# A change to a kernel

A Trainium2 kernel in Tile. Each change is traced through the code before it is run; then its result is given, and at the end why.

## The inputs

From the reference program:

~~~python
D_MODEL = 2048
BATCH = 1
SEQ = 512
DEPTH = 1
CHUNK = 64
PLE_DIM = 256
EPS = 1e-6
A_HEADS = 8
A_HEAD_DIM = 128
A_WIDTH = A_HEADS * A_HEAD_DIM
IDX_HEADS = 16
IDX_DIM = 64
TOPK_MAX = 256
R_HEADS = 8
R_KEY_DIM = 128
R_VAL_DIM = 128
R_WIDTH = R_HEADS * R_VAL_DIM
ROPE_BASE = 10000.0
N_BUCKETS = 32
MAX_DISTANCE = 128
SPLITS = (A_WIDTH, A_WIDTH, A_WIDTH, A_WIDTH,
          IDX_HEADS * IDX_DIM, IDX_DIM, IDX_HEADS,
          R_HEADS * R_KEY_DIM, R_HEADS * R_KEY_DIM,
          R_WIDTH, R_WIDTH,
          D_MODEL, D_MODEL)
IN_WIDTH = int(sum(SPLITS))
SPLIT_POINTS = tuple(int(s) for s in np.cumsum(SPLITS)[:-1])
kernel_name = 'hybrid_dsa_retention_gated_block'
_drawn_inputs = setup_inputs
def setup_inputs(seed: int = 0) -> dict:
    key = jax.random.key(seed)
    ks = jax.random.split(key, 14)
    f32 = jnp.float32
    x = jax.random.normal(ks[0], (BATCH, SEQ, D_MODEL), f32)
    p = jax.random.normal(ks[1], (DEPTH, BATCH, SEQ, PLE_DIM), f32)
    offsets = jax.random.randint(ks[2], (BATCH, 1), 0, 64) * CHUNK
    positions = (offsets + jnp.arange(SEQ)[None, :]).astype(jnp.int32)
    w_in = jax.random.normal(ks[3], (DEPTH, D_MODEL, IN_WIDTH), f32) * D_MODEL ** -0.5
    norm_gain = 1.0 + 0.02 * jax.random.normal(ks[4], (DEPTH, D_MODEL), f32)
    w_a_out = jax.random.normal(ks[5], (DEPTH, A_WIDTH, D_MODEL), f32) * A_WIDTH ** -0.5
    w_b_out = jax.random.normal(ks[6], (DEPTH, R_WIDTH, D_MODEL), f32) * R_WIDTH ** -0.5
    w_o = jax.random.normal(ks[7], (DEPTH, D_MODEL, D_MODEL), f32) * D_MODEL ** -0.5
    ret_gn_gain = 1.0 + 0.02 * jax.random.normal(ks[8], (DEPTH, R_WIDTH), f32)
    w_ple = jax.random.normal(ks[9], (DEPTH, PLE_DIM, D_MODEL), f32) * PLE_DIM ** -0.5
    w_ple_gate = jax.random.normal(ks[10], (DEPTH, D_MODEL, D_MODEL), f32) * D_MODEL ** -0.5
    rel_bias = 0.5 * jax.random.normal(ks[11], (N_BUCKETS, A_HEADS), f32)
    final_gain = 1.0 + 0.02 * jax.random.normal(ks[12], (D_MODEL,), f32)
    return {'x': x, 'p': p, 'positions': positions, 'w_in': w_in, 'norm_gain': norm_gain,
            'w_a_out': w_a_out, 'w_b_out': w_b_out, 'w_o': w_o, 'ret_gn_gain': ret_gn_gain,
            'w_ple': w_ple, 'w_ple_gate': w_ple_gate, 'rel_bias': rel_bias,
            'final_gain': final_gain}
def setup_inputs(seed=0):
    import zlib
    import numpy as np
    out = dict(_drawn_inputs(seed))
    spreads = {}
    factors = {'norm_gain': 4.383, 'ret_gn_gain': 8.0, 'rel_bias': 3.247, 'final_gain': 2.908}
    for name, (base, spread) in spreads.items():
        noise = np.random.default_rng([zlib.crc32(name.encode()), seed]).standard_normal(out[name].shape)
        drawn = base * np.exp(spread * noise) if base else spread * noise
        out[name] = __import__('jax').numpy.asarray(drawn.astype(out[name].dtype))
    for name, factor in factors.items():
        out[name] = (out[name] * factor).astype(out[name].dtype)
    return out
~~~

## The kernel

This version passes the check below. Parts that the changes do not touch are left out, as marked.

~~~python
import collections
import contextlib
import heapq
import math
import concourse.bass as bass
import concourse.tile as tile
from concourse import mybir
from concourse.expressions import RuntimeValue
F32 = mybir.dt.float32
F32R = mybir.dt.float32r
BF = mybir.dt.bfloat16
F16 = mybir.dt.float16
# ... lines 13 to 16 left out
L = 512
# ... lines 18 to 20 left out
NT = L // 128
# ... lines 22 to 33 left out
    fast = False
# ... lines 35 to 39 left out
    fast = True
# ... lines 41 to 53 left out
def block_kernel(tc, flag, cfg, xT, pT, posb, posq, w_in, w_v, w_r0, w_r1, w_ik, w_a, w_b, w_o, w_ple, w_gate,
# ... lines 55 to 57 left out
    fast = cfg.fast
    un_x, un_a, un_m, un_r, un_p = (1.0 / (cfg.w * v) for v in (cfg.x, cfg.a, cfg.m, cfg.r, cfg.p))
    with contextlib.ExitStack() as ctx:
        cp = ctx.enter_context(tc.tile_pool(name="consts", bufs=1))
        up = ctx.enter_context(tc.tile_pool(name="slots", bufs=cfg.u_bufs))
# ... lines 63 to 76 left out
        def P(name):
            return pp.tile([128, L], F32, name=name, tag="p")
# ... lines 79 to 83 left out
        def tok(t):
            return slice(128 * t, 128 * t + 128)
# ... lines 86 to 91 left out
        columns = [0]
        def column(n=1):
            c = slice(columns[0], columns[0] + n)
# ... lines 95 to 115 left out
        state = {"raw": 0, "split": 0, "rate": BG_RATE, "hold": False, "owed": False, "banks": False, "turn": False}
        in_raws, in_big, added = set(), set(), set()
        def raw(src, k0, nk, cols, plus=None):
            raws.append((src, k0, nk, cols, plus))
            return len(raws) - 1
        def block(src, chunks, cols=128):
            ids, k0 = [], 0
            for nk in chunks:
                ids.append(len(units))
                units.append((raw(src, k0, nk, cols), None, nk, cols))
                k0 += nk
            return ids
        def block_pair(s1, s2):
# ... lines 129 to 132 left out
            for r, plus in ((t, b11), (w11, b12), (w21, None), (w22, None), (t, w21), (t, None), (w11, None)):
                units.append((r, plus, 8, 128))
            return list(range(first, first + 7))
        def block_wide_pair(s1, s2):
# ... lines 137 to 142 left out
            for r, plus in ((t, (s1, 0)), (w11, None), (w21, None), (w22, None), (t, (s1, 8)), (t, None), (s, None)):
                units.extend((r[n], plus and (plus[0], plus[1] + k), 2, 512) for n, k in enumerate(ks))
# ... lines 145 to 147 left out
        def add_block(r, b):
            src, k0 = b
            _, _, nk, cols, _ = raws[r]
# ... lines 151 to 201 left out
        todo = collections.deque()
# ... lines 203 to 211 left out
        def step():
# ... lines 213 to 215 left out
            f = todo.popleft() if todo else None
# ... lines 217 to 222 left out
        def drain():
            while todo or soon:
# ... lines 225 to 227 left out
        def gemms(jobs, ahead=None, order=None, each=None, apart=0):
            pss = [P(j[4]) for j in jobs]
# ... lines 230 to 232 left out
            for s in order:
                if s < apart:
# ... lines 235 to 237 left out
                    for term in range(3):
                        for ps, seq, (_, w, parts, c, _) in zip(pss, seqs, jobs):
# ... lines 240 to 245 left out
                for ps, seq, (_, w, parts, c, _) in zip(pss, seqs, jobs):
# ... lines 247 to 259 left out
            return pss
        ALL = slice(0, L)
        def gemm(ids, parts, name, c=ALL, order=None, each=None):
            return gemms([(ids, slice(0, 128), parts, c, name)], order=order, each=each)[0]
        LO, HI = slice(0, 256), slice(256, 512)
        PRODUCTS = ("s3", "a11", "a12", "s4", "s2", "a22", "s1")
        RUNS = [(n, part) for part, ns in enumerate(((0, 1), (0, 1), (2, 3), (2, 3, 4), (4, 5), (5, 6), (6,)))
                for n in ns]
        RUNS = [(n, part % 2) for n, part in RUNS]
        SPLIT_AT = {0: 3, 2: 4, 3: 4, 4: 5, 7: 6, 8: 7, 10: 8, 12: 9}
        LOAD_AT = (0, 2, 4, 6, 8, 10, 12)
        def gemm_pair(ids, X, done, late=False, turned=False):
            p, v, q, r = (P("ps_" + n) for n in ("p", "v", "q", "r"))
# ... lines 273 to 307 left out
            banks = (v, p, q, r, p, v, p)
            runs = [(n, part, range(8)) for n, part in RUNS]
            if late:
                runs[0:4] = [(n, part, ks) for ks in (range(7), (7,)) for n, part, _ in runs[0:4]]
            ended = [0] * 7
            count = 0
            for at, (n, part, ks) in enumerate(runs):
                at = max(at - 4, 0) if late else at
                i, o = ids[n], banks[n]
# ... lines 317 to 320 left out
                if waiting and state["banks"] and 4 <= at <= 9:
# ... lines 322 to 324 left out
                for k in ks:
# ... lines 326 to 328 left out
                    for j, (co, src) in enumerate(moving):
# ... lines 330 to 336 left out
        def combos(lo, hi, name, keep=None, by=1.0, checked=False):
# ... lines 338 to 348 left out
            def sums(k):
# ... lines 350 to 355 left out
            def one(k, i):
# ... lines 357 to 359 left out
                elif i == 1:
                    sums(k)
# ... lines 362 to 400 left out
        u_rv = [block(w, (2,) * 8, n) for w, n in zip((w_r0, w_r1), RV)]
        u_av = block_wide_pair(w_v[0], w_v[1])
        u_r, u_g = [], []
        for h in range(NH):
            u_r.append(block_pair(col(RQ, h), col(RK, h)))
            for n in (2 * h, 2 * h + 1):
                g, m = ((GB, 2 * n), (GA, 2 * n - 16))[n >= 8]
                u_g.append(block_pair(col(g, m), col(g, m + 1)))
# ... lines 409 to 432 left out
        for k in range(KT):
            if k in (1, 2, 3, 4, 5, 7, 9, 11, 13, 15):
                load_to(state["raw"] + 1)
            if k < 10:
                t = U("xk")
                sp.dma_start(t, xT[:, k, :])
                xs.append(t)
# ... lines 440 to 461 left out
        ps_w = P("ps_warm")
# ... lines 463 to 465 left out
        def x_split(k):
# ... lines 467 to 470 left out
            hparts.append((h, l))
        def rstd_nat(name, ts=range(NT)):
            ps = P("ps_ms")
            for t in ts:
                pe.matmul(ps[:, t:t + 1], acc[0][:, tok(t)], ones[:, 0:1], start=True, stop=True)
            r = cp.tile([128, NT], F32, name=name)
            c = slice(ts[0], ts[-1] + 1)
# ... lines 478 to 480 left out
        def bcast(r, name, ts=range(NT)):
            ps = P("ps_bc")
            n = slice(ts[0], ts[-1] + 1)
# ... lines 484 to 486 left out
            for t in ts:
                for i, v in enumerate((rh, rl)):
                    pe.matmul(ps[:, tok(t)], v[:, t:t + 1].to_broadcast([128, 128]), identr, start=(i == 0), stop=(i == 1))
            o = U(name)
            c = slice(128 * ts[0], 128 * ts[-1] + 128)
# ... lines 492 to 503 left out
        for k in range(2, KT):
            todo.append(lambda k=k: x_split(k))
            if k == 2:
                todo.extend([None] * 3)
            else:
                todo.extend([None, None if k % 2 else lambda k=k: rms_acc(xs[k // 2 - 2], k // 2 - 2)] + [None] * (k < 6))
        for k in range(6, KT):
            todo.extend([lambda k=k: rms_acc(xs[k], k), None])
        ps_ikw, *ps_iqs = gemms([(u_ik, slice(0, 128), hparts, ALL, "ps_ikw")]
                                 + [(u_ik, slice(a, a + 128), hparts, slice(128, L), "ps_iq") for a in (128, 256, 384)], 2, apart=1)
        def iq_split(ps):
            if fast:
# ... lines 516 to 519 left out
                for l, h, o, i in ((ta, ta, slice(64, 128), slice(0, 64)), (tz, tz, slice(0, 64), slice(64, 128))):
# ... lines 521 to 530 left out
        R = {}
        kraw = U("kraw")
        act.activation(kraw, ps_ikw, AF.Copy, scale=un_x)
        ix = [iq_split(ps) for ps in ps_iqs[0:2]] + [[]]
        later(12, lambda i=ix[2]: i.extend(iq_split(ps_iqs[2])))
        def f_sum():
            dve.tensor_add(acc[0], acc[0], acc[1])
        def f_rnat():
            R["nat"] = rstd_nat("r_nat")
            acc[0] = acc[1] = None
            r2w = cp.tile([128, NT], F32, name="r2w")
            dve.tensor_mul(r2w, R["nat"], R["nat"])
            dve.tensor_scalar(r2w, r2w, 2.0 ** -5, None, op0=OP.mult)
            R["r2w"] = r2w
            if fast:
                R["natx"] = cp.tile([128, NT], F32, name="natx")
                dve.tensor_scalar(R["natx"], R["nat"], un_x, None, op0=OP.mult)
                rms = column(NT)
                dve.reciprocal(rms, R["nat"])
                dve.tensor_scalar(rms, rms, 64.0, None, op0=OP.mult)
                dve.tensor_scalar(column(NT), R["nat"], 4.0, None, op0=OP.mult)
                dve.tensor_copy(column(KT), ng)
                dve.tensor_scalar(gn, gn, cfg.a, None, op0=OP.mult)
            else:
                R["natx"] = R["nat"]
        wq = cp.tile([128, NT, 16], F32, name="wq")
        def f_keys1():
            ps = P("ps_kn")
            for t in range(NT):
                pe.transpose(ps[:, tok(t)], kraw[:, tok(t)], ident)
# ... lines 561 to 563 left out
            for t in range(NT):
                c = slice(128 * t, 128 * t + 64)
                dve.tensor_scalar(kn[:, c], ps[:, c], R["nat"][:, t:t + 1], None, op0=OP.mult)
                dve.tensor_scalar(wq[:, t, :], ps[:, 128 * t + 64:128 * t + 80], R["r2w"][:, t:t + 1], None,
# ... lines 568 to 570 left out
            R["pkn"] = ps
# ... lines 572 to 574 left out
            R["k"] = kn, kmv, krs
        def f_keys2():
            kn, kmv, krs = R["k"]
            kd = U("kd")
            for t in range(NT):
                c = slice(128 * t, 128 * t + 64)
# ... lines 581 to 583 left out
            R["kd"] = kd
        def f_values():
            v = U("rvx")
            for t in range(NT):
                act.activation(v[:, 48 * t:48 * t + 48], R["pkn"][:, 128 * t + 80:128 * t + 128], AF.Copy,
                               scale=R["nat"][:, t:t + 1])
# ... lines 590 to 595 left out
        def f_keys3():
            ps = P("ps_kT")
            for t in range(NT):
                pe.transpose(ps[:, tok(t)], R["kd"][:, tok(t)], ident)
            if fast:
                ikh, ikl = pair(U("ik"))
                act.activation(ikh, ps, AF.Copy, scale=INDEX_K)
                low_part(ikl, ps, ikh, INDEX_K, True)
            else:
                ikh = U("ikh", F32R)
                ikl = U("ikl", F32R)
                act.activation(ikh, ps, AF.Copy)
                dve.tensor_sub(ikl, ps, ikh.bitcast(F32))
            R["ik"] = ikh, ikl
        relf = U("relf")
        thr = cp.tile([128, 128], F32, name="thr")
        d2 = cp.tile([128, 2, 32], F16, name="d2")
        d_back = cp.tile([128, 1], F32, name="d_back")
        def f_bcast():
            R["b"] = bcast(R["nat"], "r_b")[0]
        def f_pos():
            rel_i = U("rel_i", I32)
            pool.tensor_tensor(rel_i, pos_i, pos_i[:, 0:1].to_broadcast([128, L]), op=OP.subtract)
            dve.tensor_copy(relf, rel_i)
            pool.tensor_tensor(posq_i, posq_i, pos_i[:, 0:1].to_broadcast([128, 128]), op=OP.subtract)
            dve.tensor_copy(thr, posq_i)
            dve.tensor_scalar(thr, thr, tb[:, 64:65], -1.0, op0=OP.add, op1=OP.mult)
            dl = R["dl"] = cp.tile([128, 32], F32, name="dl")
            dve.scalar_tensor_tensor(dl, tb[:, 32:64], tb[:, 65:66], tb[:, 0:32], op0=OP.mult, op1=OP.add)
            da = U("da")[:, 0:32]
            dve.scalar_tensor_tensor(da, dl, -1.0, dl, op0=OP.mult, op1=OP.max)
            d8 = R["d8"] = S("d8", 8)
            dve.max(d8, da)
        def f_table1():
            R["pd"] = P("ps_d")
            pe.matmul(R["pd"][:, 0:128], R["d8"][:, 0:1].to_broadcast([128, 128]), ident, start=True, stop=True)
        def f_table2():
            d8, dl = R["d8"], R["dl"]
            dve.max(d8, R["pd"][:, 0:128])
            e = cp.tile([128, 1], F32, name="d_exp")
            dve.tensor_scalar(e.bitcast(I32), d8[:, 0:1].bitcast(I32), 0x7F800000, None, op0=OP.bitwise_and)
            dve.tensor_scalar(e, e, 2.0 ** -100, None, op0=OP.max)
            up_to = cp.tile([128, 1], F32, name="d_up")
            dve.tensor_scalar(up_to.bitcast(I32), e.bitcast(I32), -1.0, 268.0 * 2 ** 23, op0=OP.mult, op1=OP.add)
            dve.tensor_scalar(d_back.bitcast(I32), e.bitcast(I32), 1.0, (-5.0 if fast else -15.0) * 2 ** 23, op0=OP.mult, op1=OP.add)
            if fast:
                dve.tensor_copy(column(), e)
            dve.tensor_scalar(dl, dl, up_to, None, op0=OP.mult)
            dve.tensor_copy(d2[:, 0, :], dl)
            dve.tensor_sub(dl, dl, d2[:, 0, :])
            dve.tensor_copy(d2[:, 1, :], dl)
        def f_rope1():
            ang = U("ang")
            dve.tensor_copy(ang, pos_i)
            dve.tensor_scalar(ang, ang, invf, None, op0=OP.mult)
            kk = U("kk")
            dve.tensor_scalar(kk, ang, TWO_PI_INV, ROUND, op0=OP.mult, op1=OP.add)
            dve.tensor_scalar(kk, kk, ROUND, None, op0=OP.subtract)
            R["ang"], R["kk"] = ang, kk
        def f_turns(i):
            ang = R["ang"]
            for c in (PI_A, PI_B, PI_C, PI_D)[2 * i:2 * i + 2]:
                dve.scalar_tensor_tensor(ang, R["kk"], -c, ang, op0=OP.mult, op1=OP.add)
            if i:
                dve.tensor_scalar(ang, ang, PI_CLAMP, -PI_CLAMP, op0=OP.min, op1=OP.max)
        def f_rope2():
            ang = R["ang"]
            st = U("st")
            act.activation(st, ang, AF.Sin)
            dve.scalar_tensor_tensor(ang, ang, -1.0, ang, op0=OP.mult, op1=OP.max)
            ct = U("ct")
            act.activation(ct, ang, AF.Sin, scale=-1.0, bias=halfpi)
            dve.tensor_scalar(st[0:64, :], st[0:64, :], -un_x, None, op0=OP.mult)
            if fast:
                dve.tensor_scalar(st[64:128, :], st[64:128, :], un_x, None, op0=OP.mult)
                dve.tensor_scalar(ct, ct, un_x, None, op0=OP.mult)
            R["ct"], R["st"] = ct, st
        rd = dp.tile([2, NT, 128, L], F32, name="rd")
        act.activation(identr, ident, AF.Copy)
        N3 = [None] * 3
        todo.extend(N3 * 2 + [f_sum] + N3 * 3 + [f_rnat] + N3 * 3 + [f_bcast, None, f_keys1] + N3 * 3 + [f_keys2] + N3 * 2 + [f_keys3] + N3 + [f_values] + N3)
        later(80, f_pos)
        later(88, f_table1)
        later(92, f_table2)
        later(96, f_rope1)
# ... lines 681 to 693 stand in the diff
                R["isc"] = B("isc")
            a = R["isc"][:, IOFF[t]:IOFF[t] + ln]
            if n == 0:
# ... lines 697 to 705 stand in the diff
        x_away = [(n, k) for k in range(cfg.x_away) for n in PRODUCTS[4:]]
        hd = dp.tile([len(x_away), 128, L], F32, name="hd") if x_away else None
        x_at = {nk: hd[i] for i, nk in enumerate(x_away)}
        xn = {}
        def xn_load(k):
            for i in (k, k + 8):
                xn[i] = U("xn")
                sp.dma_start(xn[i], xT[:, i, :])
        def xn_norm(k):
            for i in (k, k + 8):
                dve.scalar_tensor_tensor(xn[i], xn[i], ng[:, i:i + 1], R["b"], op0=OP.mult, op1=OP.mult)
        Xh, h_step = combos(lambda k: xn[k], lambda k: xn[k + 8], "h", lambda n, k: x_at.get((n, k)))
        def x_steps(k):
            load = [lambda: xn_load(k + 1)] if k < 7 else []
            return load + [lambda: xn_norm(k)] + [lambda i=i: h_step(k, i) for i in range(X_STEPS)]
        for m in range(3):
            index_tile(m, ix[m])
        for m in range(3, 8):
            ix = iq_split(gemm(u_iq[m], hparts, "ps_iq", slice(128, L)))
            index_tile(m, ix)
        mneg = cp.tile([128, 1280], BF, name="mneg")
        def f_masks():
            for t in range(1, NT):
                o = IOFF[t] + 128 * t + 64
                dve.memset(R["isc"][0:64, o:o + 64], -3.2e38)
            dve.memset(mneg[:, 0:128], 0.0)
            dve.memset(mneg[0:64, 64:128], NEG)
        todo.append(f_masks)
        state["rate"] = BG_RATES[0]
        def topk_round(t, last):
            a = R["isc"][:, IOFF[t]:IOFF[t] + 128 * (t + 1)]
            m8 = S("m8", 8)
            dve.max(m8, a)
            dve.match_replace(out=a, in_to_replace=m8, in_values=a, imm_value=-3.39e38)
            if last:
                dve.tensor_scalar(mneg[:, TOFF[t]:TOFF[t] + 128 * (t + 1)], a, -3.3e38, NEG,
                                  op0=OP.is_gt, op1=OP.mult)
        scr = dp.tile([NH, 128, 1280], F32, name="scr")
        bias_e = {}
        def bias_mask(b, i, big):
            t, gs = b
            ln = 128 * (t + 1)
            per = 1024 // ln
            if i == 0:
                if big:
                    t2 = bp.tile([128, 2560], F16, name="mk", tag="b")
                    bias_e[b] = [t2[:, 0:1024], t2[:, 1024:2048]]
                else:
                    bias_e[b] = []
            if i % per == 0 and not big:
                bias_e[b].append(up.tile([128, 1024], F16, name="mk2", tag="u"))
            q = 4 * gs[i // 4] + i % 4
            act.activation(bias_e[b][i // per][:, ln * (i % per):ln * (i % per + 1)], relf[:, :ln], AF.Sign,
                           bias=thr[:, q:q + 1])
        def bias_mm(b):
            t, gs = b
            ln = 128 * (t + 1)
            mk = bias_e.pop(b)
            per = 1024 // ln
            ps = P("ps_bias")
            for n in range(len(gs)):
                for i in range(2):
                    for j in range(4):
                        m = 4 * n + j
                        pe.matmul(ps[32 * j:32 * j + 32, ln * n:ln * n + ln], d2[:, i, :], mk[m // per][:, ln * (m % per):ln * (m % per + 1)],
                                  start=(i == 0), stop=(i == 1), tile_position=(0, 32 * j))
            return ps
        def bias_out(b, ps):
            t, gs = b
            ln = 128 * (t + 1)
            e = U("bev")
            act.activation(e[:, :ln * len(gs)], ps[:, :ln * len(gs)], AF.Copy, scale=d_back)
            for n, g in enumerate(gs):
                dst = bass.AP(tensor=scr.tensor, offset=scr.offset + 16 * (g % 8) * 1280 + TOFF[t],
                              ap=[[1280, 16], [128 * 1280, NH], [1, ln]])
                later(14 + 4 * n, lambda dst=dst, n=n: pool.dma_start(out=dst, in_=e[:, ln * n:ln * n + ln]))
        def bias_banks(banks):
            for b, ps in [(b, bias_mm(b)) for b in banks]:
                bias_out(b, ps)
        def topk_halves(r, t):
            a = R["isc"][:, IOFF[t]:IOFF[t] + 128 * (t + 1)]
            m8 = []
            def largest():
                m8.append(S("m8", 8))
# ... lines 790 to 798 left out
        for r in range(16):
            for t in range(1, NT):
                f = lambda r=r, t=t: topk_round(t, r == 15)
                halves[f] = topk_halves(r, t)
                rounds.append(f)
        bg.append(lambda: xn_load(0))
        for k in range(8):
            bg.extend(x_steps(k))
        bg.extend([lambda: None] * 3)
        bg.extend(rounds)
        n_behind = [-len(bg)]
        if not fast:
            bg.append(lambda: state.update(rate=BG_RATES[3]))
        banks = [(t, tuple(range(8 * t + g, 8 * t + g + n))) for t, n in reversed(tuple(enumerate((4, 2, 1, 1))))
                 for g in range(0, 8, n)]
        for n in range(0, len(banks), 4):
            run = banks[n:n + 4]
            bg.extend([lambda b=b, i=i, j=j: bias_mask(b, i, j > 1 and not fast) for j, b in enumerate(run)
                       for i in range(4 * len(b[1]))])
            bg.append(lambda run=run: waiting.append(run))
# ... lines 819 to 835 left out
        def values(ids, n, each=lambda s: None):
            pss = [P("ps_vn") for _ in range(NT)]
            seq = ksteps(ids)
            for s, (i, k) in enumerate(seq):
# ... lines 840 to 844 left out
                for t in range(NT):
                    o = pss[t][:, 0:n]
                    pe.matmul(o, a[:, tok(t)], h[:, k], start=(s == 0), stop=False)
                    pe.matmul(o, a[:, tok(t)], l[:, k], start=False, stop=False)
                    pe.matmul(o, b[:, tok(t)], h[:, k], start=False, stop=(s == KT - 1))
                    step()
                each(s)
            return pss
        def normal(ps, t, n):
            v = U("rv")
            act.activation(v[:, 0:n], ps[:, 0:n], AF.Copy, scale=R["natx"][:, t:t + 1])
# ... lines 856 to 858 left out
        def retention(h):
            hc = slice(128 * (h % 4), 128 * (h % 4) + 128)
# ... lines 861 to 865 left out
            ct, st = R["ct"], R["st"]
# ... lines 867 to 886 left out
            def scores():
                ps = E["ps"] = P("ps_rs")
                for t in range(NT):
                    pe.matmul(ps[:, tok(t)], E[1][:, tok(t)], E[0][:, tok(t)], start=True, stop=True)
            def decay():
                at = E["at"] = U("at")
                dve.tensor_mul(at.rearrange("p (t q) -> p t q", t=NT), E["ps"].rearrange("p (t q) -> p t q", t=NT),
                               dect[:, None, 0:128].to_broadcast([128, NT, 128]))
            def keys(i):
                if i == 0:
                    ps = E["pk"] = P("ps_t")
                    for t in range(3):
                        pe.transpose(ps[:, tok(t)], E[1][:, tok(t)], ident)
# ... lines 900 to 902 left out
            def states(i):
                if i == 0:
                    ps = E["ps"] = P("ps_kv")
                    for t in range(3):
                        pe.matmul(ps[:, tok(t)], E["kn"][:, tok(t)], rv[:, tok(t)], start=True, stop=True)
# ... lines 908 to 910 left out
                else:
                    for t in (1, 2):
                        dve.scalar_tensor_tensor(E["s"][:, tok(t)], E["s"][:, tok(t - 1)], g128, E["ps"][:, tok(t)],
                                                 op0=OP.mult, op1=OP.add)
            def values_out(t):
                if t == 0:
                    E["py"] = P("ps_y")
                    E["st"] = S("gst", 24)
                    E["mv"] = S("gmv", 8)
                o = E["py"][:, tok(t)]
                pe.matmul(o, E["at"][:, tok(t)], rv[:, tok(t)], start=True, stop=(t == 0))
                if t:
                    pe.matmul(o, E["qt"][:, tok(t - 1)], E["s"][:, tok(t - 1)], start=False, stop=True)
            def norm():
                st, mv, py = E["st"], E["mv"], E["py"]
                for t in range(NT):
                    dve.bn_stats(st[:, 6 * t:6 * t + 6], py[:, tok(t)])
# ... lines 928 to 933 left out
            def scale():
                mv, rs = E["mv"], E["rs"]
                yn = U("yn")
                for t in range(NT):
                    dve.tensor_scalar(yn[:, tok(t)], E["py"][:, tok(t)], mv[:, 2 * t:2 * t + 1], rs[:, t:t + 1],
# ... lines 939 to 950 left out
            steps += [(n, lambda i=i: states(i)) for i, n in enumerate((42, 44, 46))]
# ... lines 952 to 961 left out
        for i in range(2):
# ... lines 963 to 967 left out
            for t, ps in enumerate(values(u_rv[i], RV[i], each)):
# ... lines 969 to 997 left out
        def values_pair(ids):
            banks = {}
            E = {}
            def copy(n, b):
                E[n] = [U(n) for _ in range(2)]
                for j in range(2):
                    act.activation(E[n][j], banks[b][j], AF.Copy)
            def out(f, b, n, i, half, at=(0, 0), *rest):
                for j in range(2):
                    later(at[j], lambda j=j: value_out(i, 2 * half + j, f, banks[b][j], E[n][j], *(rest or ((2, 3, 10),))))
            def last():
                copy("e3", "p")
                for f, b, n, half, at in ((dve.tensor_sub, "p", "pv", 1, (2, 6)), (dve.tensor_add, "r", "e3", 0, (10, 16))):
                    for j in range(2):
                        low = LAST_LOWS[2 * half + j] - at[j]
                        later(at[j], lambda f=f, b=b, n=n, half=half, j=j, low=low: value_out(
                            1, 2 * half + j, f, banks[b][j], E[n][j], (6, low, low + 13) if fast else (6, 9, 22), True))
# ... lines 1015 to 1022 left out
            for n, b in enumerate("vpqrpvp"):
                if b not in banks:
                    banks[b] = [P("ps_v" + b) for _ in range(2)]
                seq = ksteps(ids[n])
                for s, (i, k) in enumerate(seq):
# ... lines 1028 to 1033 left out
                    for j in range(2):
                        a, c = x[:, tok(j)], x[:, tok(2 + j)]
                        o = banks[b][j]
# ... lines 1037 to 1051 left out
        def gate_pair(ids, finish):
            if state["banks"]:
# ... lines 1054 to 1070 left out
        if fast:
            while len(bg) > n_behind[0]:
                late_rounds.extend(halves[bg.popleft()])
# ... lines 1074 to 1089 left out
        state["banks"] = True
        for n, u in enumerate(u_rz):
# ... lines 1092 to 1118 left out
        def attention_head(h):
            hc = slice(128 * (h % 4), 128 * (h % 4) + 128)
            E = {}
            mx = S("mx", 4)
            sums = S("sums", 4)
# ... lines 1124 to 1133 left out
            def values_load(i):
                if h % 4 == 0:
# ... lines 1136 to 1138 left out
                    av.append(t)
                    sp.dma_start(t.bitcast(F32) if i < 6 and not fast else t, vd[h // 4, i])
                if fast and i == NT - 1:
                    E["v"] = tuple(zip(*(pair(t) for t in av)))
# ... lines 1143 to 1146 left out
            def logits(t):
                ln = 128 * (t + 1)
                ps = P("ps_l")
                if t or fast:
                    three(ps[:, :ln], E["aqs"], E["aks"], tok(t), slice(0, ln))
                else:
                    pe.matmul(ps[:, :ln], E["aq"][:, tok(t)], E["ak"][:, 0:ln], start=True, stop=True)
                lg = E["bm"][:, TOFF[t]:TOFF[t] + ln]
                dve.tensor_tensor_reduce(out=lg, in0=ps[:, :ln], in1=lg, scale=1.0, scalar=-3e38,
                                         op0=OP.add, op1=OP.max, accum_out=mx[:, t:t + 1])
            def exps():
# ... lines 1158 to 1160 left out
                for t in range(NT):
                    lg = E["bm"][:, TOFF[t]:TOFF[t] + 128 * (t + 1)]
                    act.activation(lg, lg, AF.Exp, bias=nm[:, t:t + 1], scale=by, accum_out=sums[:, t:t + 1])
            def normalize():
                ri = S("ri", 4)
                dve.reciprocal(ri, sums)
# ... lines 1167 to 1169 left out
            def turn(i):
                ps = E["pt", i] = P("ps_pt")
                js = [(0, t) for t in range(4)] if i == 0 else [(1, 1), (1, 2), (1, 3), (3, 3)] if i == 1 \
                    else [(2, 2), (2, 3)]
                for n, (j, t) in enumerate(js):
                    pe.transpose(ps[:, tok(n)], E["bm"][:, TOFF[t] + 128 * j:TOFF[t] + 128 * j + 128], ident)
# ... lines 1176 to 1191 left out
            def low(i):
                n = (512, 384, 256)[i]
                c = slice(JOFF[i], JOFF[i] + n)
# ... lines 1195 to 1203 left out
            def outs(n):
                if n == 0:
                    E["po"] = P("ps_o")
# ... lines 1207 to 1219 left out
            def gate(i):
# ... lines 1221 to 1225 left out
                else:
                    aparts.append(split(E["z"], "a", gain=cfg.a))
            steps = [(-18, loads)] + [(-5, lambda: parts("aq")), (-4, lambda: parts("ak"))] * (not fast) + [(1, mask)]
            steps += [(2 * i, lambda i=i: values_load(i)) for i in range(NT if fast else 7)]
            steps += [(n, lambda t=t: logits(t)) for t, n in enumerate((6, 7, 8, 9))]
            steps += [(10, exps), (13, normalize), (15, lambda: gate(0))]
            steps += [(19, lambda i=i: turn(i)) for i in range(3)]
            steps += [(n, lambda i=i: high(i)) for i, n in enumerate((20, 20, 21))]
            steps += [(n, lambda i=i: low(i)) for i, n in enumerate((21, 21, 22))]
            steps += [(n, lambda i=i: outs(i)) for i, n in enumerate((25, 25, 27, 27))]
# ... lines 1236 to 1238 left out
        def b_load(h):
            t = U("bk")
            sp.dma_start(t, bd[h])
            later(25, lambda: bparts.append(split(t, "b", 1, gn[:, h:h + 1])))
        for n in range(NH // 2):
            if n == NH // 2 - 1:
                while bg or waiting:
                    bg.popleft()() if bg else bias_banks(waiting.popleft())
                todo.extend([late_round] * len(late_rounds))
# ... lines 1248 to 1253 left out
        def gate_load(m):
            if m < 16:
                gates.append(U("sg"))
# ... lines 1257 to 1272 left out
        for m in PAIRED:
# ... lines 1274 to 1281 left out
            if m >= 8:
                todo.extend([lambda k=m - 8, i=i: x_step(k, i) for i in (1, 0, 2, 3)])
# ... lines 1284 to 1288 left out
        for m in range(8):
# ... lines 1290 to 1303 left out
            if m == 7:
                todo.extend([None] * 24)
                for k in range(2):
                    t = U("pk")
                    sp.dma_start(t, pT[:, k, :])
                    todo.append(lambda t=t: pparts.append(split(t, "p", 1, gain=cfg.p)))
                todo.extend([None] * 20)
            gemm_pair(u_d[m], Xm, done, late=(m == 0))
        R_ORDER = [k + 8 * i for i in range(2) for k in range(7)] + [7, 15]
        todo.extend([lambda k=k: r_split(k) for k in R_ORDER])
# ... lines 1314 to 1316 left out
        for n, k in enumerate(SUM_ORDER):
            for i, at in ((0, 0), (2, 2), (3, 5)):
                later(18 + 8 * n + at, lambda k=k, i=i: r_sums(k, i))
        for m in range(MF):
# ... lines 1321 to 1325 left out
            ps = P("ps_pw")
# ... lines 1327 to 1337 left out
        A, C3 = slice(0, 384), slice(384, 512)
        ypair = {}
        BOTH = slice(0, 2 * L)
# ... lines 1341 to 1352 left out
        def finish_pair(n, s):
# ... lines 1354 to 1369 left out
            def sums():
# ... lines 1371 to 1376 left out
            for i, f in zip(at, (mul, own, add, squares, lambda: gains(0), lambda: gains(1), sums)):
# ... lines 1378 to 1401 left out
        for n, u in enumerate(u_ep):
# ... lines 1403 to 1423 left out
        def b_rms():
            ps = P("ps_mb")
            pe.matmul(ps[:, 0:1], acc[0][:, C3], ones[:, 0:1], start=True, stop=True)
            dve.tensor_scalar(r3[:, 2:3], ps[:, 0:1], 1.0 / D, EPS, op0=OP.mult, op1=OP.add)
        def turn_r():
            ps = P("ps_rn")
            for j in range(4):
                pe.transpose(ps[:, tok(j)], (rt if fast else ys)[MF + j][:, C3], ident)
            act.activation(rn, ps, AF.Copy)
        N2 = [None] * 2
        todo.extend(N2 + [lambda k=k: p_load(k) for k in range(2)])
        for m in range(6):
            todo.extend([lambda m=m: y_load(m)] + N2)
        todo.extend([None] * 6 + [b_sum])
        for m in (6, 8, 10):
            todo.extend(N2 + [lambda m=m: y_load(m)])
        todo.extend([lambda j=j: residual(MF + j) for j in range(4)])
        todo.extend([None] * 4 + [b_rms, None, None, turn_r])
        def wide(ids, parts, pss, ms, natural):
            seq = ksteps(ids)
            for s, (i, k) in enumerate(seq):
# ... lines 1445 to 1451 left out
                for ps, j in zip(pss, ms):
# ... lines 1453 to 1456 left out
                    else:
                        pe.matmul(ps[:, A], h[:, k, tok(j)], a, start=first, stop=False)
                        pe.matmul(ps[:, A], h[:, k, tok(j)], b, start=False, stop=False)
                        pe.matmul(ps[:, A], l[:, k, tok(j)], a, start=False, stop=last)
# ... lines 1461 to 1481 left out
        def judge2():
            F["pe"] = [P("ps_e") for _ in range(2)]
            for ps, c in zip(F["pe"], (slice(0, L), slice(L, STATS))):
# ... lines 1485 to 1494 left out
        pgs = [P("ps_pg") for _ in range(4)]
# ... lines 1496 to 1498 left out
        sg = [U("sg") for _ in range(4)]
        for j in range(4):
            act.activation(sg[j][:, A], pgs[j][:, A], AF.Sigmoid, scale=un_r)
        def sq_add(j):
            dve.tensor_add(acc[0][:, A], acc[0][:, A], sg[j][:, A])
        for j in range(4):
            pw = P("ps_pw")
            wide(u_t[1], pparts, [pw], [j], False)
            y = ys[MF + j]
            mul_scaled(sg[j][:, A], pw[:, A], sg[j][:, A], un_p)
            (pool if j == 1 else dve).tensor_add(y[:, A], (rt[MF + j] if fast else y)[:, A], sg[j][:, A])
            act.activation(sg[j][:, A], y[:, A], AF.Square)
            if j == 1:
                sq_add(0)
            if j == 2 and fast:
                judge2()
        for j in range(1, 4):
            sq_add(j)
        for j in range(4):
            y = ys[MF + j]
            act.activation(y[:, A], y[:, A], AF.Copy, scale=fg[:, MF + j:MF + j + 1])
        if fast:
            registers = nc.alloc_registers("flag")
            later(15, lambda: load_flag(ET.DVE, ET.Activation, ET.Pool, ET.SP))
        todo.extend([None] * 6 + [a_rms, judge3 if fast else None, None, a_bc])
        todo.extend([lambda m=m: (a_out(m), a_out(m + 1)) for m in range(0, 16, 2)])
        pg, pw = P("ps_tg"), [P("ps_tw") for _ in range(2)]
        wide(u_t[0], rparts, [pg], [0], True)
        s = U("sg")
        act.activation(s, pg, AF.Sigmoid, scale=un_r)
        act.activation(wact[:, 0:1], ones[:, 0:1], AF.Sqrt)
        seq = ksteps(u_t[1])
        split_to(len(units))
        for c, o in zip((LO, HI), pw):
            for n, (i, k) in enumerate(seq):
                h, l = loaded[i]
                a, b = pparts[n][0][:, C3], pparts[n][1][:, C3]
                pe.matmul(o[:, LO], a, h[:, k, c], start=(n == 0), stop=False)
                pe.matmul(o[:, LO], a, l[:, k, c], start=False, stop=False)
                pe.matmul(o[:, LO], b, h[:, k, c], start=False, stop=(n == 1))
                step()
        drain()
        pns = [P("ps_yn") for _ in range(MF // 4)]
        for m in range(MF):
            pe.transpose(pns[m // 4][:, tok(m % 4)], ys[m][:, C3], ident)
        if fast:
            load_flag(ET.PE)
        sq = U("sq")
        for i, c in enumerate((LO, HI)):
            mul_scaled(s[:, c], pw[i][:, LO], s[:, c], un_p)
            dve.tensor_add(s[:, c], s[:, c], rn[:, c])
            act.activation(sq[:, c], s[:, c], AF.Square, accum_out=r3[:, i:i + 1])
        e = r3[:, 2:3]
        dve.scalar_tensor_tensor(e, r3[:, 0:1], 1.0 / D, e, op0=OP.mult, op1=OP.add)
        rms, rl = cp.tile([128, 1], F32, name="rms"), cp.tile([128, 1], F32, name="rl")
        act.activation(rms, r3[:, 1:2], AF.Sqrt, scale=1.0 / D, bias=e)
        sf = U("sf")
        dve.tensor_mul(sf, s, fgn)
        dve.reciprocal(rl, rms)
        for c in (LO, HI):
            act.activation(sf[:, c], sf[:, c], AF.Copy, scale=rl)
        sp.dma_start(out_b[:, MF * 128:], sf)
        for q in range(MF // 4):
            o = U("yo")
            if q == 1:
                act.activation(o, pns[q], AF.Copy, scale=rl)
            else:
                dve.tensor_scalar(o, pns[q], rl, None, op0=OP.mult)
            (sp, act, act)[q].dma_start(out_b[:, L * q:L * q + L], o)
        if fast:
            return RuntimeValue.of_register_unchecked(registers, min_val=0, max_val=1)
RV = 480, 496
MF = 12
ME = 4
DONE_AT = (1, 2, 3, 6, 7, 8, 9), (3, 5, 8, 25, 31, 34, 36), (3, 5, 8, 18, 20, 21, 23)
SUM_ORDER = (0, 1, 2, 3, 5, 6, 7, 4)
IN_RAWS = 2
AHEAD = 3
LOADS = 5
BG_RATE = 4
BG_RATES = (2, 5, 40, 7, 6)
ADD_LAG = 24
X_BACK = (4, 6, 8, 10, 12, 14, 22, 24, 26, 28, 30, 32)
# ... lines 1582 to 1587 stand in the diff
ROUNDS_AT = 19, 44
ROUNDS_IN_HEAD = 15, 44, 106, 106
QK_LOW = 5, 9
THR = [None, -90, -63, -45, -31, -22, -15, -11, -7, -6, -5, -4, -3, -2, -1, 0,
       1, 2, 3, 4, 5, 6, 7, 8, 12, 16, 23, 32, 46, 64, 91]
ROW = [15, 14, 13, 12, 11, 10, 9, 8, 7, 6, 5, 4, 3, 2, 1, 0,
       17, 18, 19, 20, 21, 22, 23, 24, 25, 26, 27, 28, 29, 30, 31]
def _layout(x, p, positions, w_in, norm_gain, w_a_out, w_b_out, w_o, ret_gn_gain,
            w_ple, w_ple_gate, rel_bias, final_gain):
    import numpy as np
    f32 = np.float32
    def tiles(w, c=128):
        k, n = w.shape
        return np.ascontiguousarray(w.reshape(k // 128, 128, n // c, c).transpose(2, 1, 0, 3))
    def chans(v):
        return v.reshape(-1, 128).T
    w = np.asarray(w_in)[0]
    o = {}
    o["xT"] = np.ascontiguousarray(np.asarray(x)[0].T.reshape(KT, 128, L).transpose(1, 0, 2))
    o["pT"] = np.ascontiguousarray(np.asarray(p)[0, 0].T.reshape(2, 128, L).transpose(1, 0, 2))
    pos = np.asarray(positions)[0]
    o["posb"] = np.ascontiguousarray(np.broadcast_to(pos[None, :], (128, L)))
    o["posq"] = np.ascontiguousarray(np.repeat(pos.reshape(128, 4).T, 32, axis=0))
    o["w_in"] = np.concatenate([tiles(w[:, a:b]) for a, b in
                                ((0, 2048), (3072, 5120), (5200, 7248), (8272, 13392))])
    o["w_v"] = tiles(w[:, 2048:3072], 512)
    rv = w[:, 7248:8272].reshape(D, 2, 512)
    for i in range(2):
        o[f"w_r{i}"] = tiles(rv[:, i, :RV[i]], RV[i])[0]
    o["w_ik"] = np.ascontiguousarray(
        np.concatenate([w[:, 5120:5200], rv[:, 0, RV[0]:], rv[:, 1, RV[1]:], w[:, 4096:4480]],
                       axis=1).reshape(KT, 128, 512).transpose(1, 0, 2))
    o["w_a"] = tiles(np.asarray(w_a_out)[0])
    o["w_b"] = tiles(np.asarray(w_b_out)[0])
    o["w_o"] = tiles(np.asarray(w_o)[0])
    o["w_ple"] = np.ascontiguousarray(
        np.asarray(w_ple)[0].reshape(2, 128, 16, 128).transpose(1, 2, 0, 3).reshape(128, 32, 128))
    o["w_gate"] = tiles(np.asarray(w_ple_gate)[0])
    o["w_gt"] = tiles(np.asarray(w_ple_gate)[0][:, 1536:], 512)
    o["w_pt"] = tiles(np.asarray(w_ple)[0][:, 1536:], 512)
    o["fgb"] = np.ascontiguousarray(np.broadcast_to(np.asarray(final_gain)[None, 1536:], (128, 512)))
    tab = np.asarray(rel_bias)
    t = np.zeros((128, 66), f32)
    for q in range(4):
        for b in range(31):
            t[32 * q + b, 8 * q:8 * q + 8] = tab[ROW[b]]
            t[32 * q + b, 32 + 8 * q:40 + 8 * q] = tab[ROW[b - 1]]
        t[32 * q:32 * q + 32, 64] = [-1e9] + [i - 0.5 for i in THR[1:]] + [1e9]
        t[32 * q:32 * q + 32, 65] = [1.0] + [-1.0] * 31
    o["tab"] = t
    o["gains"] = np.ascontiguousarray(np.concatenate(
        [chans(np.asarray(norm_gain)[0]), chans(np.asarray(final_gain)), chans(np.asarray(ret_gn_gain)[0])], axis=1))
    c = np.zeros((128, 130), f32)
    c[:, :128] = np.eye(128)
    c[:, 128] = np.tile((10000.0 ** (-np.arange(64) / 64.0)).astype(f32), 2)
    c[:, 129] = math.pi / 2
    o["cst"] = c
    s = np.arange(128)[:, None]
    q = np.arange(128)[None, :]
    dec = np.zeros((128, NH, 257))
    for h in range(NH):
        g = math.log(1.0 - 2.0 ** (-5.0 - h))
        dec[:, h, :128] = np.where(q // 64 >= s // 64, np.exp(g * np.abs(q - s)), 0.0) * 128.0 ** -0.5
        dec[:, h, 128:256] = np.exp(g * (q + 1.0))
        dec[:, h, 256] = np.exp(g * (127.0 - s[:, 0])) * 128.0 ** -0.5
    o["dec"] = dec.astype(f32)
    return o
OUTS = {"y": (128, MF, 384), "ya": (128, 16 - MF, 384), "yb": (128, D)}
def _assemble(y, ya, yb):
    import numpy as np
    def rows(t):
        return t.transpose(2, 1, 0).reshape(t.shape[2], -1)
    return np.concatenate([np.concatenate([rows(y), rows(ya)], axis=1), yb])[None]
def kernel(**inputs):
    import numpy as np
    import concourse.bacc as bacc
    from concourse.bass_utils import run_bass_kernel_spmd
    arrays = _layout(**inputs)
    nc = bacc.Bacc("TRN2", target_bir_lowering=False, num_devices=1, dynamic_dma_scratch_size=1024)
    args = [nc.dram_tensor(n, a.shape, mybir.dt.from_np(a.dtype), kind="ExternalInput").ap()
            for n, a in arrays.items()]
    for n, shape in OUTS.items():
        args.append(nc.dram_tensor(n, shape, F32, kind="ExternalOutput").ap())
# ... lines 1671 to 1678 left out
~~~

## The check

Each version is built for the chip and then run in the instruction-level simulator with its race detector on. The run must end, and the outputs must be finite and agree with the reference within bounds. A version can fail by a data race, a semaphore race, a deadlock, NaN or inf, wrong values, a read of memory that it has not written, or a refusal by the build. The simulator fills memory that was never written with NaN and refuses most reads of bytes that still belong to an earlier tile. Tile gives a tile its slot at its first write; tiles of one tag take their slots in the order in which the code first writes them, while other ready work may be reordered; a deadlock over slots is found when the kernel is built.

## Change 1, to the kernel above

~~~diff
--- before.py
+++ after.py
@@ -681,13 +681,14 @@
         later(104, lambda: f_turns(0))
         later(112, lambda: f_turns(1))
         later(120, f_rope2)
-        def index_score(n, lhsT, t):
+        def index_mm(ps, n, lhsT, t):
             ikh, ikl = R["ik"]
             ln = 128 * (t + 1)
-            ps = P("ps_is")
             q = lhsT[:, tok(t)]
             pe.matmul(ps[:, :ln], q, ikh[:, :ln], start=True, stop=False)
             pe.matmul(ps[:, :ln], q, ikl[:, :ln], start=False, stop=True)
+        def index_sum(ps, n, t):
+            ln = 128 * (t + 1)
             rl = U("relu")
             act.activation(rl[:, :ln], ps[:, :ln], AF.Relu)
             if n == 0 and t == 1:
@@ -697,9 +698,35 @@
                 dve.tensor_scalar(a, rl[:, :ln], wq[:, t, n:n + 1], None, op0=OP.mult)
             else:
                 dve.scalar_tensor_tensor(a, rl[:, :ln], wq[:, t, n:n + 1], a, op0=OP.mult, op1=OP.add)
+        def index_score(n, lhsT, t):
+            ps = P("ps_is")
+            index_mm(ps, n, lhsT, t)
+            index_sum(ps, n, t)
+        def index_rows(banks, m, ix, ts):
+            ikh, ikl = R["ik"]
+            for t in ts:
+                ln = 128 * (t + 1)
+                banks[t] = [P("ps_is") for _ in range(2)]
+                for ps, q in zip(banks[t], ix):
+                    pe.matmul(ps[:, :ln], q[:, tok(t)], ikh[:, :ln], start=True, stop=False)
+            for t in ts:
+                ln = 128 * (t + 1)
+                for ps, q, r in zip(banks[t], ix, (slice(0, 64), slice(64, 128))):
+                    pe.matmul(ps[:, :ln], q[r, tok(t)], ikl[r, :ln], start=False, stop=True)
         def index_tile(m, ix):
             if m > 1:
-                todo.extend(N3)
+                todo.extend(N3[fast:])
+            if fast:
+                banks = {}
+                runs = BATCHES[m]
+                rows = [lambda ts=ts: index_rows(banks, m, ix, ts) for ts in runs]
+                todo.append(rows[0])
+                for n, ts in enumerate(runs):
+                    sums = [lambda s=s, t=t: index_sum(banks[t][s], 2 * m + s, t) for t in ts for s in range(2)]
+                    if n + 1 < len(runs):
+                        sums[-1] = lambda f=sums[-1], g=rows[n + 1]: (f(), g())
+                    todo.extend(sums)
+                return
             for s in range(2):
                 for t in range(1, NT):
                     todo.append(lambda s=s, t=t: index_score(2 * m + s, ix[s], t))
@@ -1582,6 +1609,7 @@
 HEAD = 13
 WARM = 11
 MANUAL = True
+BATCHES = [((1,), (2, 3))] * 8
 LAST_LOWS = 44, 100, 15, 22
 QUERIES = 18
 ROTATE_AT = (0, 3, 5, 7), (8, 9, 11, 13)
~~~

### Trace

1. The hunks in order.
   - Hunk 1 (681): `index_score` is cut into `index_mm` (two matmuls into a given `ps`) and `index_sum` (Relu into `U("relu")`, then DVE work on `R["isc"]`). `P("ps_is")` moves out.
   - Hunk 2 (697): a new `index_score` wraps both. `index_rows(banks, m, ix, ts)` takes two PSUM tiles of tag "p" per `t`, runs 128-row matmuls against `ikh`, then 64-row ones against `ikl[r]`. In the fast case `index_tile` queues `rows` and `sums` by `BATCHES[m]`, and the spacer becomes `N3[fast:]`.
   - Hunk 3 (1582): `BATCHES = [((1,), (2, 3))] * 8`.

2. Names and Python scoping. `BATCHES` stands at module level beside `MANUAL` and `LAST_LOWS`, so it exists when `block_kernel` runs. It has 8 entries, and `m` runs over `range(3)` and `range(3, 8)`, so indices are 0 to 7. `N3[fast:]` with True is `N3[1:]`, two Nones; with False it is all three, as before. Does a late-bound loop variable spoil a closure? `ts=ts`, `s=s`, `t=t`, and `f=sums[-1], g=rows[n + 1]` are defaults. The default `sums[-1]` is evaluated before the assignment, so there is no self-call. `banks` is a fresh dictionary per call. These close.

3. The non-fast path. `index_score` creates `ps`, writes `[:, :ln]` with start then stop, then sums with its own `ln`. The old and new instruction sequences are equal.

4. The fast path for m = 0. `runs` is `((1,), (2, 3))`. The queue is: rows(1); sum(n=0,t=1); sum(n=1,t=1) followed by rows(2,3); sum(0,2); sum(1,2); sum(0,3); sum(1,3). At n = 0 in the enumeration `n + 1 < 2`, so rows[1] is attached; at n = 1 nothing is attached. Every `banks[t]` is set before its first sum. Each of the 6 sums occurs once.

5. Is `R["isc"]` made before use? `index_sum` creates it at `n == 0 and t == 1`. The first sum in the queue is `index_sum(banks[1][0], 0, 1)`, so creation is first. For each `t`, n = 0 (the plain multiply that initialises) precedes n = 1 (the accumulate). The old order was all t for s = 0, then s = 1. Only the order across different `t` changes, and those column ranges are separate through `IOFF[t]`. For one range, n still rises 0 to 15 through m = 7. The sum order is kept.

6. Is `ix` filled when `zip(banks[t], ix)` reads it? For m = 2, `ix[2]` starts as `[]`, filled by `later(12, ... i.extend(...))`. An empty list would silently skip the matmuls. The queue ahead of index tile 2 holds the long `todo.extend(N3 * 2 + [f_sum] + ...)`, about fifty entries, plus 7 entries for m = 0 and 7 for m = 1. At one `todo.popleft()` per step, delay 12 is due much earlier. The same list object is held by the lambda. For m ≥ 3 the list comes from the finished gemm. `R["ik"]` is read when the lambda runs, after `f_keys3` in the same queue.

7. Is the 64-row product the right one? In `iq_split` the loop names `(ta, ta, slice(64, 128), slice(0, 64))` and `(tz, tz, slice(0, 64), slice(64, 128))`, with targets `l, h, o, i`. By those names `ta` has its high part at 0:64 and its low at 64:128, and `tz` the opposite. The body is left out. The full-height `ikh` matmul gives (qh + ql)·kh, provided the keys are repeated in both halves, which both old matmuls also need. The `ikl` matmul took (qh + ql)·kl. The new one takes r = 0:64 for the first tile and 64:128 for the second, the high halves, so it gives qh·kl. Only ql·kl is dropped.

8. How large is that loss? It is the product of two residues, the term a three-product split omits; `logits` also uses a helper called `three`. For two halves of a 16-bit pair the product of residues is of second order. If the parts are F16, it is near 2^-24 relative, about fp32 rounding. The dtype inside `pair` is left out. A near-tie in top-k could flip in principle, but other rounding is of that size.

9. Operand legality. `q[r, tok(t)]` and `ikl[r, :ln]` start on the same partition, 0 or 64, with K = 64, M = 128, N = 256, 384 or 512. The largest output is 512 fp32, exactly one bank. The Trainium skill, TensorE page, takes the row tile from the operands' start partitions, which must be 0, 32, 64 or 96; both qualify. The output starts at partition 0 and covers 128.

10. Row tiles and bank conflicts. The skill's PSUM page says two TensorE writes from different row tiles of one tiling mode into one bank and quadrant raise a collision. The 0:64 matmuls write `banks[t][0]` and the 64:128 ones `banks[t][1]`. These are different tiles of one PSUM pool, and two live tiles never share a bank. Does the preceding 128-row matmul into the same bank overlap the 64-row one? It occupies both row groups, so the smaller one is not an independent row tile beside it, and the TensorE page says matmuls start and complete in program order. For ts = (1,): full ps0, full ps1, low ps0, low ps1. The low ps0 uses rows 0:64, which full ps1 also occupies. For (2, 3) four full matmuls precede four low ones, in four banks. No bank receives both row groups' 64-row writes.

11. Accumulation flags. Each bank gets one `start=True` over all 128 output partitions and `:ln`, then one `stop=True` over the same columns. Groups open at once lie in different banks, so no start clears another's bits. `index_sum` reads exactly `:ln`.

12. PSUM slots. Rows(2,3) needs four banks together, where the old code needed one. The sums of t = 1 are emitted before rows(2,3), so their two banks are released by work that asks for no bank. Beside a `gemm` with one bank the need is 5. `values` holds four (`pss`), and if the backlog reaches it the sum is 8, the bank count. A further tile such as `ps_d` would then wait. Can that wait close a cycle? Once the four index banks are written, their readers need only `relu`, `wq` and `isc`, so they can run and free banks. The four first writes need only slots. `gemm_pair` with p, v, q, r is likewise 4 + 4. The backlog at the 8-bank `values_pair` would matter, but index tile 7 is queued long before it. The lines setting the pool size and using `MANUAL` are left out, so a residual risk stays.

13. Queue lengths. For m > 1 the old count was 3 + 6 = 9; the new one is 2 + 1 + 6 = 9. For m = 0 and 1 it rises from 6 to 7. `f_masks` shifts by two steps and still follows every sum. The top-k rounds in `bg` stand behind all `x_steps` of eight k plus `xn_load`, so a shift of two does not bring a round before the masks. The U tiles of `ix` live about as long as before.

14. Weighing. Names, order, initialisation, flags and row halves close. The riskiest new access is the 64-row pair running beside each other, closed by `zip(banks[t], ix, (slice(0, 64), slice(64, 128)))`, which gives each row half its own bank. What remains is slot pressure from four banks at once, then the dropped ql·kl product. Neither leads to a failure in the printed lines, so the forecast is a pass.

Verdict before the run: it passes the check (chance of passing: 82 in 100).

### Result

The version passed the check.

## Why change 1 passed

A near version failed with a data race:

~~~text
PsumBankConflict: PSUM bank conflict (core 0): PE WRITE(ps_is_870) and the earlier PE WRITE(ps_is_870) both use PSUM bank 4, partitions 0-31, and nothing orders them: the earlier instruction is PE instruction #764 and engine PE is only synchronized with PE instructions through #714. PSUM collision: two Tensor Engine matmuls from different row tiles (stationary operands at SBUF partitions 0 and 64, tiling mode 64x128) write the same PSUM bank quadrant (partitions 0-127 and 0-127) without ordering. The PE array runs different row tiles of one tiling mode concurrently; on trn2 this is NRT error 1004 (PSUM_COLLISION) at 4 or more fp32 columns per matmul and silently wrong sums at 1-2 columns.
[cut]
~~~

From that version to this one:

~~~diff
--- before.py
+++ after.py
@@ -707,9 +707,11 @@
             for t in ts:
                 ln = 128 * (t + 1)
-                pss = banks[t] = [P("ps_is") for _ in range(2)]
-                for i, (rows, k) in enumerate(((0, ikh), (1, ikh), (0, ikl))):
-                    for s in range(2):
-                        r = slice(64, 128) if rows != s else slice(0, 64)
-                        pe.matmul(pss[s][:, :ln], ix[s][r, tok(t)], k[r, :ln], start=(i == 0), stop=(i == 2))
+                banks[t] = [P("ps_is") for _ in range(2)]
+                for ps, q in zip(banks[t], ix):
+                    pe.matmul(ps[:, :ln], q[:, tok(t)], ikh[:, :ln], start=True, stop=False)
+            for t in ts:
+                ln = 128 * (t + 1)
+                for ps, q, r in zip(banks[t], ix, (slice(0, 64), slice(64, 128))):
+                    pe.matmul(ps[:, :ln], q[r, tok(t)], ikl[r, :ln], start=False, stop=True)
         def index_tile(m, ix):
             if m > 1:
@@ -1608,5 +1610,5 @@
 WARM = 11
 MANUAL = True
-BATCHES = [((1,), (2, 3))] * 3 + [((1, 2, 3),)] * 4 + [((1,), (2, 3))]
+BATCHES = [((1,), (2, 3))] * 8
 LAST_LOWS = 44, 100, 15, 22
 QUERIES = 18
~~~

The riskiest place is PSUM bank ownership in `index_rows`. The near version walked `((0, ikh), (1, ikh), (0, ikl))` with `r = slice(64, 128) if rows != s else slice(0, 64)`. Bank 0 therefore got rows 0:64, then 64:128, then 0:64. Bank 1 got 64:128, 0:64, 64:128. Each bank was written from both row tiles. The message says exactly this of `ps_is_870`: stationary operands at partitions 0 and 64, tiling mode 64x128, same bank quadrant, nothing ordering them. It does not say which of the three products collided.

In this version the `ikh` product is one full-height matmul, `q[:, tok(t)]`. Only the `ikl` product uses 64 rows, and `zip(banks[t], ix, (slice(0, 64), slice(64, 128)))` gives each row half its own bank. No bank meets two row tiles of one tiling mode within an accumulation.

The rule comes from the message and from the Trainium skill's PSUM page, which agree: TensorE writes from different row tiles of one tiling mode must not share a bank and quadrant unordered. The sums keep their order: for each `t`, n = 0 initialises and later heads accumulate.

The near version also had batches of `(1, 2, 3)`, six banks at once; its message does not concern that.

The trace in hindsight. The forecast was right. Step 10 decided it: "No bank receives both row groups' 64-row writes" is the rule that the near version broke. Step 8 is false in one number: "near 2^-24 relative". An F16 residue reaches 2^-11 of its value, so the product of two reaches 2^-22. The recounts of steps 4 and 13 hold: 6 sums, 7 entries for m of 0 and 1, 9 before and after for the rest. Step 7 read the halves from a loop whose body is left out. Step 8 guessed the dtype of `pair`, and step 12 lacked the pool size. The pass settles the slot doubt for the build and the effect of dropping ql·kl for the tested inputs. The chip was not run.

To carry over. When an accumulation is cut into matmuls of fewer rows, list for each PSUM bank the start partition of every stationary operand written into it. Two different row tiles of one tiling mode must not write one bank and quadrant unordered: separate banks serve, and a full-height matmul for the shared product avoids the split.
